# A change to a kernel

A Trainium2 kernel in Tile. Each change is traced through the code before it is run; then its result is given, and at the end why.

## The inputs

From the reference program:

~~~python
D_MODEL = 1024
BATCH = 1
SEQ = 256
DEPTH = 1
HG_HEADS = 8
HG_KEY_DIM = 128
HG_VAL_DIM = D_MODEL // HG_HEADS
HG_KEY = HG_HEADS * HG_KEY_DIM
HG_VAL = HG_HEADS * HG_VAL_DIM
HG_CHUNK = 64
SG_GROUPS = 8
SG_GROUP_DIM = 64
SG_WIDTH = SG_GROUPS * SG_GROUP_DIM
SG_CHUNK = 128
FFN_HIDDEN = ((8 * D_MODEL // 3 + 255) // 256) * 256
PLE_DIM = 256
EPS = 1e-6
IN_SPLITS = (HG_KEY, HG_KEY, HG_KEY, HG_VAL, HG_VAL, SG_WIDTH, SG_WIDTH, D_MODEL, D_MODEL)
N_IN = HG_KEY * 3 + HG_VAL * 2 + SG_WIDTH * 2 + D_MODEL * 2
HEAD_DIM_A = 64
N_HEADS_A = 8
WIDTH_A = N_HEADS_A * HEAD_DIM_A
DILATED_BRANCHES = ((128, 1), (512, 4), (2048, 16))
N_HEADS_B = 8
QK_NOPE_DIM = 64
QK_ROPE_DIM = 32
V_HEAD_DIM = 64
QK_HEAD_DIM_B = QK_NOPE_DIM + QK_ROPE_DIM
Q_LORA_RANK = 768
KV_LORA_RANK = 256
WIDTH_B = N_HEADS_B * V_HEAD_DIM
ROPE_THETA = 10000.0
MIX_WIDTH = WIDTH_A + WIDTH_B
D_FF = 4 * D_MODEL
REL_BUCKETS = 32
REL_MAX_DIST = 2048
Q_BLOCK = 128
IN_WIDTH = sum(IN_SPLITS_2)
def setup_inputs(seed=0):
    out = dict(first_inputs(seed))
    for name, value in second_inputs(seed + 1).items():
        if name != "x":
            out[name + "_2"] = value
    return out
def setup_inputs(seed=0):
    import zlib
    import numpy as np
    out = dict(_drawn_inputs(seed))
    spreads = {}
    factors = {'sg_ln_b': 5.306,
     'norm_mix_g_2': 5.322,
     'qnorm_a_g_2': 8.0,
     'knorm_a_g_2': 8.0,
     'cq_norm_g_2': 8.0,
     'ckv_norm_g_2': 8.0,
     'qnorm_b_g_2': 8.0,
     'knorm_b_g_2': 8.0,
     'norm_ffn_g_2': 5.669}
    for name, (base, spread) in spreads.items():
        noise = np.random.default_rng([zlib.crc32(name.encode()), seed]).standard_normal(out[name].shape)
        drawn = base * np.exp(spread * noise) if base else spread * noise
        out[name] = __import__('jax').numpy.asarray(drawn.astype(out[name].dtype))
    for name, factor in factors.items():
        out[name] = (out[name] * factor).astype(out[name].dtype)
    return out
~~~

## The kernel

This version passes the check below. Parts that the changes do not touch are left out, as marked.

~~~python
import math
from contextlib import ExitStack
import numpy as np
import concourse.bass as bass
import concourse.tile as tile
from concourse import mybir
from concourse._compat import with_exitstack
F32 = mybir.dt.float32
F32R = mybir.dt.float32r
BF16 = mybir.dt.bfloat16
I32 = mybir.dt.int32
U32 = mybir.dt.uint32
# ... lines 13 to 15 left out
PSUM = bass.MemoryType.PSUM
DRAM = bass.MemoryType.DRAM
P = 128
S = 256
NT = S // P
D = 1024
EPS = 1e-6
TINY = float(np.finfo(np.float32).tiny)
NEG = -1e30
# ... lines 25 to 27 left out
def cols(a, b, step=512, k0=0, k1=None):
    return [(c, min(step, b - c), k0, k1) for c in range(a, b, step)]
WEIGHTS = {
# ... lines 31 to 46 left out
    "w_uq_2": (768, cols(0, 768, 384)),
    "w_ukv_2": (256, cols(0, 1024)),
    "w_o_2": (1024, cols(0, 1024, 512, 4, 8) + cols(0, 1024, 512, 0, 4)),
# ... lines 50 to 52 left out
def units(name):
    k, blocks = WEIGHTS[name]
    out, off = {}, 0
    for c0, n, ka, kb in blocks:
        kb = kb or k // P
        for k0 in range(ka, kb, 1024 // n):
            nk = min(1024 // n, kb - k0)
            out.setdefault((c0, ka), []).append((off, k0, nk, n))
            off += P * nk * n
    return out
def packed(name, w):
    parts = []
    for (c0, _), pieces in units(name).items():
        for off, k0, nk, n in pieces:
            sub = w[k0 * P : (k0 + nk) * P, c0 : c0 + n].reshape(nk, P, n)
            parts.append(sub.transpose(1, 0, 2).reshape(-1))
    return np.concatenate(parts)
def t5_bucket(dist):
    dist = np.asarray(dist, dtype=np.int64)
    safe = np.maximum(dist, 1).astype(np.float32)
    large = 16 + (np.log(safe / 16) / math.log(2048 / 16) * 16).astype(np.int64)
    return np.where(dist < 16, dist, np.minimum(large, 31))
def constants():
    ident = np.eye(P, dtype=np.float32)
    flip = ident[::-1].copy()
    r = np.arange(P)
    masks = np.zeros((P, len(LEVELS), 64), np.uint32)
    for i, m in enumerate(LEVELS):
        a, b = r[:, None] % 64, r[None, :64]
        masks[:, i, :] = (a // (2 * m) == b // (2 * m)) & (a // m != b // m)
    inv = (1.0 / (np.float32(10000.0) ** (np.arange(0, 32, 2, dtype=np.float32) / np.float32(32)))).astype(np.float32)
    inv = np.broadcast_to(inv, (P, 16)).copy()
    d = 255 - np.arange(384)
    live = (d >= 0) & (d < S)
    mult = (d <= 128).astype(int) + ((d % 4 == 0) & (d <= 512)) + (d % 16 == 0)
    ok = live & (mult > 0)
    hot = np.zeros((33, 384), np.float32)
    b = t5_bucket(np.maximum(d, 0))
    hot[b[ok], np.nonzero(ok)[0]] = 1.0
    hot[32] = np.where(ok, np.log(np.maximum(mult, 1)), NEG).astype(np.float32)
    causal = np.where(r[None, :] <= r[:, None], 0.0, NEG).astype(np.float32)
    return {
        "c_f": np.concatenate([ident, flip, causal, inv], axis=1),
        "c_mask": masks.reshape(P, -1),
# ... lines 97 to 99 left out
def tile_kernel(ctx, tc, a, dbg=None):
    nc = tc.nc
    act = nc.scalar.activation
    ve = nc.vector
    def dump(name, ap):
        if dbg is not None and name in dbg:
            nc.gpsimd.dma_start(dbg[name], ap)
    const = ctx.enter_context(tc.tile_pool(name="const", bufs=1))
    wraw = ctx.enter_context(tc.tile_pool(name="wraw", bufs=5))
    whl = ctx.enter_context(tc.tile_pool(name="whl", bufs=5))
    small = ctx.enter_context(tc.tile_pool(name="small", bufs=2))
    slots = ctx.enter_context(tc.tile_pool(name="slots", bufs=12))
    psa = ctx.enter_context(tc.tile_pool(name="psa", bufs=5, space=PSUM))
    psm = ctx.enter_context(tc.tile_pool(name="psm", bufs=3, space=PSUM))
    uid = [0]
    def nm(s):
        uid[0] += 1
        return f"{s}_{uid[0]}"
    WOFF = 400
    def stream(name, c0, ka=0):
        out = []
        for off, k0, nk, n in units(name)[c0, ka]:
            w = nk * n
            with tc.high_priority(offset=WOFF):
                raw = wraw.tile([P, 1024], F32, tag="raw", name=nm("raw"))
                hi = whl.tile([P, 1024], F32R, tag="hi", name=nm("hi"))
                lo = whl.tile([P, 1024], F32R, tag="lo", name=nm("lo"))
                nc.sync.dma_start(raw[:, :w], a[name][off : off + P * w].rearrange("(p x) -> p x", p=P))
                split((hi[:, :w], lo[:, :w]), raw[:, :w])
            for i in range(nk):
                sl = slice(i * n, (i + 1) * n)
# ... lines 131 to 146 stand in the diff
        i0 = max(0, len(ws) - 8) if skew else len(ws)
        steps = [(i, t) for i in range(i0) for t in range(NT)]
        steps += [(i, t) for t in range(NT) for i in range(i0, len(ws))]
        for i, t in steps:
            kt, hi, lo, n = ws[i]
            st, sp = first and i == 0, last and i == len(ws) - 1
            xh, xl = (z[:, t * P : (t + 1) * P] for z in xT[kt])
            mm = nc.tensor.matmul(ps[t][:, :n], xh, hi, start=st, stop=False)
            if t and i == i0:
                tc.keep_in_program_order(mm)
            nc.tensor.matmul(ps[t][:, :n], xh, lo, start=False, stop=False)
            nc.tensor.matmul(ps[t][:, :n], xl, hi, start=False, stop=sp)
            if (t == NT - 1 or i >= i0) and i % 2:
                pump()
    def mm_feat(ws, xT, ps):
        n = ws[0][3]
        for i, (kt, hi, lo, _) in enumerate(ws):
            st, sp = i == 0, i == len(ws) - 1
            xh, xl = xT[kt]
            for m in range(n // P):
                o = ps[m // 2][:, (m % 2) * S : (m % 2 + 1) * S]
                sl = slice(m * P, (m + 1) * P)
# ... lines 169 to 173 left out
    def tok_block(name, c0, xT, skew=False):
        ps = [acc() for _ in range(NT)]
        mm_tok(stream(name, c0), xT, ps, skew)
        return ps
    def feat_block(name, c0, xT):
        n = units(name)[c0, 0][0][3]
        ps = [acc() for _ in range(n // 256)]
        mm_feat(stream(name, c0), xT, ps)
        return ps
    def slot(shape, dtype=F32, tag="b4"):
        return slots.tile(shape, dtype, tag=tag, name=nm("b"))
    def split(dst, src):
        return (
            act(dst[0], src, AF.Copy),
            ve.tensor_tensor(dst[1], src, dst[0].bitcast(F32), ALU.subtract),
        )
    def parts(kt, alloc=None):
        groups = []
        for k in range(0, kt, 4):
            n = min(4, kt - k)
            groups.append(tuple((alloc or slot)([P, n, S], F32R) for _ in range(2)))
        return groups, [tuple(z[:, k % 4] for z in groups[k // 4]) for k in range(kt)]
    def transpose_in(groups, src, t, g0, n):
        for i in range(0, n, 4):
            c = min(4, n - i)
            ps = psm.tile([P, 512], F32, tag="ms", name=nm("tp"))
            for j in range(c):
# ... lines 201 to 210 stand in the diff
        jk = small.tile([P, 1024], BF16, tag="jk", name=nm("jk"), bufs=1)
        act(jk[:, : x.shape[-1]], x, AF.Square, scale=float(width) ** -0.5, accum_out=ss)
    def rstd(pieces, width):
        ss = small.tile([P, 2], F32, tag="ss", name=nm("ss"), bufs=4)
        r = small.tile([P, 1], F32, tag="r1", name=nm("r"), bufs=6)
        sum_sq(pieces[0], width, ss[:, 0:1])
        nc.gpsimd.tensor_scalar(ss[:, 0:1], ss[:, 0:1], EPS, None, ALU.add)
        if len(pieces) == 2:
            sum_sq(pieces[1], width, ss[:, 1:2])
            nc.gpsimd.tensor_tensor(ss[:, 0:1], ss[:, 0:1], ss[:, 1:2], ALU.add)
        last[0] = nc.gpsimd.tensor_tensor(r, ss[:, 0:1], nhalf[:, 0:1], ALU.pow)
        return r
    def rows(*names):
        ns = [a[n].shape[0] for n in names]
        w = sum(ns)
        g = small.tile([P, 1024 if w > 256 else w], F32, tag="gb" if w > 256 else f"gb{w}", name=nm("g"))
        out, o = [], 0
        for name, n in zip(names, ns):
            with tc.high_priority(offset=900):
                nc.sync.dma_start(g[:, o : o + n], a[name].rearrange("(o n) -> o n", o=1).to_broadcast([P, n]))
            out.append(g[:, o : o + n])
            o += n
        return out if len(out) > 1 else out[0]
    HALF = [slice(j * 512, (j + 1) * 512) for j in range(2)]
    def crit():
        return tc.high_priority(offset=4000)
    def s512():
        return small.tile([P, 512], F32, tag="s512", name=nm("y"), bufs=3)
    def load_x():
        x = [slot([P, D]) for _ in range(NT)]
# ... lines 241 to 243 left out
    def scaled(x, r, g, t, groups):
        for j in range(2):
            y = s512()
            if r is None:
# ... lines 248 to 250 left out
            transpose_in(groups, y, t, j, 4)
    pre = ctx.enter_context(tc.tile_pool(name="pre", bufs=1))
    drp = ctx.enter_context(tc.tile_pool(name="drp", bufs=1, space=DRAM))
    plx = ctx.enter_context(ExitStack())
    plp = plx.enter_context(tc.tile_pool(name="plp", bufs=1))
    pw = [plp.tile([P, D], F32, name=f"pw{t}") for t in range(NT)]
    def ple_block(j):
        ps = tok_block("w_ple", 512 * j, pT)
        for t in range(NT):
            act(pw[t][:, HALF[j]], ps[t], AF.Copy)
    WOFF = 0
    with tc.high_priority(offset=10**6):
        x0 = load_x()
        g_row = small.tile([P, 1024], F32, tag="gb", name="g_row")[0:1]
        nc.scalar.dma_start(g_row, a["norm_mix_pre"].rearrange("(o n) -> o n", o=1))
        ident = const.tile([P, P], F32, name="ident")
        nc.scalar.dma_start(ident, a["c_f"][:, :P])
        praw = s512().rearrange("p (k s) -> p k s", k=2)
        nc.scalar.dma_start(praw, a["pT"].rearrange("(k p) s -> p k s", p=P))
        c_f = const.tile([P, 2 * P + 16], F32, name="c_f")
        nhalf = const.tile([P, 8], F32, name="nhalf")
        nc.gpsimd.memset(nhalf, -0.5)
        ones = const.tile([1, P], F32, name="ones")
        nc.gpsimd.memset(ones, 1.0)
        g0 = []
        for j in range(2):
            g0.append(acc())
            nc.tensor.matmul(g0[j], ones, g_row[:, HALF[j]], start=True, stop=True)
        hG, hT = parts(8)
        for t in range(NT):
            r = rstd([x0[t]], D)
            for j in range(2):
                y = s512()
                ve.scalar_tensor_tensor(y, x0[t][:, HALF[j]], r, g0[j], ALU.mult, ALU.mult)
                transpose_in(hG, y, t, j, 4)
        pG, pT = parts(2)
# ... lines 287 to 293 stand in the diff
    WOFF = 400
    flip = c_f[:, :P]
    causal = c_f[:, P : 2 * P]
    inv_freq = c_f[:, 2 * P :]
    lb = const.tile([P, 16], F32, name="lb")
    lb1 = const.tile([P, 16], F32, name="lb1")
    gam = fm[:, 0:16]
    mx = const.tile([P, 16], F32, name="mx")
    ve.tensor_tensor(mx, gam, gam, ALU.max)
    ve.tensor_tensor(mx, gam, mx, ALU.subtract)
    ex = const.tile([P, 16], F32, name="ex")
    act(ex, mx, AF.Exp)
    rx = const.tile([P, 16], F32, name="rx")
    ve.reciprocal(rx, ex)
    ve.tensor_tensor(ex, ex, rx, ALU.mult)
    ve.tensor_tensor(lb, ex, ex, ALU.subtract)
    ve.tensor_scalar(lb1, lb, -1.0, 1.0, ALU.mult, ALU.add)
    mix = ctx.enter_context(ExitStack())
    gla = mix.enter_context(tc.tile_pool(name="gla", bufs=2))
    def gla_inputs(grp):
        sets = []
        for i in range(2):
            sets.append((
                gla.tile([P, 4, 2, S], F32, tag="G", name=nm("G")),
                gla.tile([P, 2, 2, S], F32, tag="T0", name=nm("T0")),
                gla.tile([P, 2, S], F32, tag="q", name=nm("q")),
            ))
        ps = feat_block("w_in", grp * 512, hT)
        if grp == 0:
            ple_block(1)
        for i in range(2):
            q = sets[i][2]
            v = ps[i].rearrange("p (h s) -> p h s", h=2)
            sg = gla.tile([P, 2, S], F32, tag="sg", name=nm("sg"))
            act(sg, v, AF.Sigmoid)
            ve.tensor_tensor(q, v, sg, ALU.mult)
        for d in range(2):
            ps = feat_block("w_in", 1024 * (1 + d) + grp * 512, hT)
            for i in range(2):
                G, T0, q = sets[i]
                v = ps[i].rearrange("p (h s) -> p h s", h=2)
                sg = gla.tile([P, 2, S], F32, tag="sg", name=nm("sg"))
                act(T0[:, d], v, AF.Sigmoid)
                act(sg, v, AF.Sigmoid, scale=-1.0)
                for h in range(2):
                    c = d * 8 + grp * 4 + i * 2 + h
                    act(T0[:, d, h], T0[:, d, h], AF.Identity, scale=lb1[:, c : c + 1], bias=lb[:, c : c + 1])
                    act(G[:, 3 * d, h], sg[:, h], AF.Copy, scale=lb1[:, c : c + 1])
# ... lines 342 to 344 left out
    def mixed(G, arr, astep, h, start, m, size):
        base = G[:, arr, h, start : start + 1]
        dims = [list(base.ap[0]), [2 * m, size // (2 * m)], [astep * 2 * S + m, 2], [1, m]]
        return bass.AP(base.tensor, base.offset, dims)
    def at_blocks(AT, p0, p1, t0, n):
        base = AT[p0:p1, 0, 0, t0 : t0 + 1]
        return bass.AP(base.tensor, base.offset, [list(base.ap[0]), [2 * S + P, 2], [S, 2], [1, n]])
    def gla_scores(st3, AT):
        G, T, q = st3
        C = gla.tile([P, 4, 64], F32, tag="C", name=nm("C"))
        ks = gla.tile([P, 2, S], F32, tag="ks", name=nm("ks"), bufs=1)
        ve.tensor_tensor(ks, G[:, 0], G[:, 3], ALU.add)
        def scores(fn):
            ps = psm.tile([P, 4, 64], F32, tag="ms", name=nm("sc"))
# ... lines 359 to 367 left out
        def update(m):
            w = S // m
            for r in range(2):
# ... lines 371 to 374 left out
                dims, tdims = [list(base.ap[0]), [2 * S, 2]], [list(tb.ap[0]), [2 * w, 2]]
                if m == 64:
                    dims += [[S, 2], [1, m]]
# ... lines 378 to 385 left out
            Tn = gla.tile([P, 2, 2, w // 2], F32, tag=f"T{2 * m}", name=nm("T"), bufs=1)
# ... lines 387 to 391 left out
        ps = scores(lambda h, o, b: (at(ks, h, o, b), at(q, h, o, b)))
        act(C, ps, AF.Copy)
        yield
        for li, m in enumerate(LEVELS):
            kx = gla.tile([P, 2, S], F32, tag="kx", name=nm("kx"), bufs=2)
            act(kx.rearrange("p h (b r m) -> p (h b) r m", r=2, m=m), mixed(G, 0, 3, 0, 0, m, 2 * S), AF.Copy)
            ps = scores(lambda h, o, b: (at(kx, h, o, b), mixed(G, 1, 1, h, o + b, m, 64)))
            ve.copy_predicated(C, c_mask[:, li].unsqueeze(1).to_broadcast([P, 4, 64]), ps)
            T = update(m)
            yield
        ps = scores(lambda h, o, b: (G[:, 3 if b else 0, h, o + b : o + b + 64], G[:, 1 if b else 2, h, o + 64 - b : o + 128 - b]))
        for b in range(2):
            pr = slice(b * 64, (b + 1) * 64)
            act(at_blocks(AT, b * 64, b * 64 + 64, b * 64, 64), C[pr].rearrange("p (t h) x -> p t h x", t=2), AF.Copy)
            act(at_blocks(AT, b * 64, b * 64 + 64, 64 - b * 64, 64), ps[pr].rearrange("p (t h) x -> p t h x", t=2), AF.Copy)
        update(64)
        yield
        ps = psm.tile([P, 2, 2, P], F32, tag="ms", name=nm("sc"))
        for h in range(2):
            nc.tensor.matmul(ps[:, 0, h], G[:, 0, h, 0:P], G[:, 2, h, P:], start=True, stop=True)
# ... lines 412 to 422 stand in the diff
        for t in range(NT):
            po = psm.tile([P, 4, P], F32, tag="ms", name=nm("po"))
            for h in range(4):
                c = (grp * 4 + h) * P
                for s in range(NT):
                    nc.tensor.matmul(
                        po[:, h], ATs[h // 2][:, s, h % 2, t * P : (t + 1) * P], v_sb[s][:, c : c + P],
                        start=s == 0, stop=s == NT - 1,
                    )
            ss = small.tile([P, 4], F32, tag="sso", name=nm("ss"), bufs=2)
            for h in range(4):
                jk = small.tile([P, 1024], BF16, tag="jk", name=nm("jk"), bufs=1)
                act(jk[:, :P], po[:, h], AF.Square, scale=P ** -0.5, accum_out=ss[:, h : h + 1])
            r = power(ss, 4)
            for h in range(4):
                c = (grp * 4 + h) * P
                z = gz[t][:, c : c + P]
# ... lines 440 to 446 stand in the diff
        ps = tok_block("w_in", 3072 + 512 * j, hT)
        for t in range(NT):
            act(v_sb[t][:, HALF[j]], ps[t], AF.Copy)
    lng, lnb = rows("sg_ln_g", "sg_ln_b")
    swT = slot([P, 8, P])
    nc.gpsimd.dma_start(swT, a["sg_wT"].rearrange("p (g t) -> p g t", g=8))
    sv, u_sb = slot([P, NT, 512]), slot([P, NT, 512])
    ps = tok_block("w_in", 5632, hT)
    for t in range(NT):
        s0 = small.tile([P, 1], F32, tag="s0", name=nm("s0"))
        act(sv[:, t], ps[t], AF.Gelu, accum_out=s0)
        mu = small.tile([P, 1], F32, tag="mu", name=nm("mu"))
        nc.gpsimd.tensor_scalar(mu, s0, -1.0 / 512, None, ALU.mult)
        ve.tensor_scalar(sv[:, t], sv[:, t], mu, None, ALU.add)
        r = rstd([sv[:, t]], 512)
        ve.scalar_tensor_tensor(sv[:, t], sv[:, t], r, lng, ALU.mult, ALU.mult)
        ve.tensor_tensor(sv[:, t], sv[:, t], lnb, ALU.add)
    ps = tok_block("w_in", 5120, hT)
# ... lines 465 to 467 left out
    for gg in range(2):
        pg = psm.tile([P, 4, 2, 64], F32, tag="ms", name=nm("pg"))
        for g in range(4):
            gi = gg * 4 + g
            nc.tensor.matmul(pg[:, g], swT[:, gi], sv[:, :, gi * 64 : (gi + 1) * 64], start=True, stop=True)
        for g in range(4):
            gi = gg * 4 + g
            uu = u_sb[:, :, gi * 64 : (gi + 1) * 64]
            ve.scalar_tensor_tensor(uu, pg[:, g], fm[:, 16 + gi : 17 + gi], uu, ALU.add, ALU.mult)
# ... lines 477 to 479 left out
    sets1 = gla_inputs(1)
    hgn = rows("hg_norm")
    gz = [slot([P, D]) for _ in range(NT)]
    for j in range(2):
        ps = tok_block("w_in", 4096 + 512 * j, hT)
        for t in range(NT):
            z = gz[t][:, HALF[j]]
            sg = s512()
            act(sg, ps[t], AF.Sigmoid)
            ve.tensor_tensor(z, ps[t], sg, ALU.mult)
            ve.tensor_tensor(z, z, hgn[:, HALF[j]], ALU.mult)
        if j == 0:
# ... lines 492 to 498 stand in the diff
        for t in range(NT):
            act(m_b[t][:, HALF[j]], ps[t], AF.Sigmoid)
    for j in range(2):
        ps = tok_block("w_b", 512 * j, bT)
        for t in range(NT):
            z = m_b[t][:, HALF[j]]
            ve.tensor_tensor(z, ps[t], z, ALU.mult)
    sga = [slot([P, D]) for _ in range(NT)]
    for j in range(2):
        ps = tok_block("w_in", 6144 + 512 * j, hT)
        for t in range(NT):
            act(sga[t][:, HALF[j]], ps[t], AF.Sigmoid)
    drain()
    with crit():
        gla_out(AT1, 1)
# ... lines 514 to 521 left out
    for j in range(2):
        ps = tok_block("w_a", 512 * j, aT, skew=j == 1)
        with crit():
            for t in range(NT):
                z = sga[t][:, HALF[j]]
                ve.tensor_tensor(z, ps[t], z, ALU.mult)
                ve.tensor_tensor(z, z, m_b[t][:, HALF[j]], ALU.add)
                transpose_in(mG, z, t, j, 4)
    def residual_norm(xn, ps, x, g, t):
        r = rstd([ps[0][t], ps[1][t]], D)
        for j in range(2):
            z = xn[t][:, HALF[j]]
            ve.scalar_tensor_tensor(z, ps[j][t], r, g[:, HALF[j]], ALU.mult, ALU.mult)
            ve.tensor_tensor(z, z, x[t][:, HALF[j]], ALU.add)
    gpost = rows("norm_mix_post")
    ps = [tok_block("w_out", 512 * j, mT, skew=True) for j in range(2)]
    g2 = rows("norm_ffn_pre")
    x1 = [slot([P, D]) for _ in range(NT)]
    h2G, h2T = parts(8)
    with crit():
        for t in range(NT):
            residual_norm(x1, ps, x0, gpost, t)
# ... lines 544 to 550 stand in the diff
        nc.gpsimd.dma_start(pos_i, a["positions_2"].rearrange("(t p) -> p t", p=P))
        pos_f = pre.tile([P, NT], F32, name="pos_f")
        ve.tensor_copy(pos_f, pos_i)
        ang = pre.tile([P, NT, 16], F32, name="ang")
        for t in range(NT):
            ve.tensor_scalar(ang[:, t], inv_freq, pos_f[:, t : t + 1], None, ALU.mult)
        MAGIC = 12582912.0
        C1, C2 = 6.28125, 0.00193500518798828125
        C3 = 2.0 * math.pi - C1 - C2
        kk = pre.tile([P, NT, 16], F32, name="kk")
        ve.tensor_scalar(kk, ang, 1.0 / (2.0 * math.pi), MAGIC, ALU.mult, ALU.add)
        ve.tensor_scalar(kk, kk, -MAGIC, None, ALU.add)
        for c in (C1, C2, C3):
            ve.scalar_tensor_tensor(ang, kk, -c, ang, ALU.mult, ALU.add)
        PI = 3.1415925
        ve.tensor_scalar(kk, ang, math.pi / 2, None, ALU.is_gt)
        ve.tensor_scalar(trig[:, 0], ang, math.pi / 2, None, ALU.add)
        ve.scalar_tensor_tensor(trig[:, 0], kk, -2.0 * math.pi, trig[:, 0], ALU.mult, ALU.add)
# ... lines 569 to 574 stand in the diff
        nc.gpsimd.dma_start(rb[0:32], a["rel_bias_2"])
        hot = s512()[:33, :384]
        nc.gpsimd.dma_start(hot, a["c_hot"])
        yield
        pb = psm.tile([P, 512], F32, tag="ms", name="pb")
        nc.tensor.matmul(pb[:8, :384], rb, hot, start=True, stop=True)
        vec = s512()[:8, :384]
        act(vec, pb[:8, :384], AF.Copy)
        vd = drp.tile([8, 384], F32, name="vd")
        nc.gpsimd.dma_start(vd, vec)
        toe = [slot([P, 4, S]) for _ in range(2)]
        va = vd[:]
        for i in range(2):
            nc.gpsimd.dma_start(toe[i], bass.AP(va.tensor, va.offset + i * 4 * 384, [[1, P], [384, 4], [1, S]]))
        yield
        for i in range(4):
            pb = psm.tile([P, 512], F32, tag="ms", name=nm("pb"))
            nc.tensor.matmul(pb, flip, toe[i // 2][:, 2 * (i % 2) : 2 * (i % 2) + 2], start=True, stop=True)
            act(bias_a[:, 2 * i : 2 * i + 2], pb.rearrange("p (h s) -> p h s", h=2), AF.Copy)
    def hidden(pool, n_slots=0):
        left = [n_slots]
        def alloc(shape, dtype):
            left[0] -= 1
            return slot(shape, dtype) if left[0] >= 0 else pool.tile(shape, dtype, tag=nm("hid"), name=nm("hid"))
        return alloc
    ffx = ctx.enter_context(ExitStack())
    ffp = ffx.enter_context(tc.tile_pool(name="ffp", bufs=1))
    fft = ffx.enter_context(tc.tile_pool(name="fft", bufs=2))
    r2 = [rstd([x1[t]], D) for t in range(NT)]
    rep = ffp.tile([P, S], F32, name="rep")
    rep2 = rep.unsqueeze(1).to_broadcast([P, 2, S])
    hidG, hid = parts(FF1 // P, hidden(ffp))
    tabs = tables()
    for c0, n, _, _ in cols(0, FF1):
        if c0 == 0:
            pg = tok_block("w_gate", c0, h2T, skew=True)
            sgs = []
            for t in range(NT):
                sg, gt = fft.tile([P, 512], F32, tag="sg", name=nm("sg")), s512()
                act(sg, pg[t], AF.Sigmoid, scale=r2[t])
                act(gt, pg[t], AF.Copy, scale=r2[t])
                ve.tensor_tensor(sg, gt, sg, ALU.mult)
                sgs.append(sg)
            pu = tok_block("w_up", c0, h2T, skew=True)
# ... lines 619 to 621 left out
            for t in range(NT):
                pr = psm.tile([P, P], F32, tag="ms", name=nm("pr"))
                nc.tensor.matmul(pr, r2[t].to_broadcast([P, P]), ident, start=True, stop=True)
                act(rep[:, t * P : (t + 1) * P], pr, AF.Copy)
            continue
        if c0 >= 1024 and tabs is not None:
            with ExitStack() as es:
                for ins in (*marks, last[0]):
                    es.enter_context(tc.issue_after(ins.ins))
                next(tabs, None)
        pg = feat_block("w_gate", c0, h2T)
        sgs = []
        for i in range(n // 256):
# ... lines 635 to 639 left out
            sgs.append(sg.rearrange("p (k s) -> p k s", k=2))
# ... lines 641 to 646 left out
    gpost = rows("norm_ffn_post")
    ps = [tok_block("w_down", 512 * j, hid, skew=j == 1) for j in range(2)]
    x2 = [slot([P, D]) for _ in range(NT)]
# ... lines 650 to 656 left out
    gm2 = rows("norm_mix_g_2")
    x3 = [slot([P, D]) for _ in range(NT)]
    xG, xT = parts(8)
    ps = [tok_block("w_ple_gate", 512 * j, x2T, skew=True) for j in range(2)]
    with crit():
        for t in range(NT):
            for j in range(2):
                sg = s512()
                act(sg, ps[j][t], AF.Sigmoid)
                ve.tensor_tensor(sg, sg, pw[t][:, HALF[j]], ALU.mult)
                ve.tensor_tensor(x3[t][:, HALF[j]], sg, x2[t][:, HALF[j]], ALU.add)
            scaled(x3[t], None, gm2, t, xG)
    r3 = [rstd([x3[t]], D) for t in range(NT)]
    plx.close()
    atx = ctx.enter_context(ExitStack())
# ... lines 672 to 692 stand in the diff
            ve.scalar_tensor_tensor(ck, ck, r, gkv, ALU.mult, ALU.mult)
            transpose_in(cqG, cq, t, 0, 6)
            transpose_in(ckG, ck, t, 0, 2)
    def qkv_block(j):
        z = slot([P, NT, 512])
        ps = tok_block("w_in_2", 512 * j, xT)
# ... lines 699 to 742 stand in the diff
        nmx = small.tile([P, 8], F32, tag="nmx", name=nm("nmx"))
        den = small.tile([P, 8], F32, tag="den", name=nm("den"))
        rd = small.tile([P, 8], F32, tag="rd", name=nm("rd"))
        po = psm.tile([P, 4, P], F32, tag="ms", name=nm("po"))
        for h0 in range(0, 8, 2 * c):
            pair = [psm.tile([P, c, n], F32, tag="ms", name=nm("lg")) for _ in range(2)]
            for h in range(c):
# ... lines 750 to 833 stand in the diff
                ve.tensor_tensor(hx[t][:, HALF[j]], ps[j][t], x3[t][:, HALF[j]], ALU.add)
            scaled(hx[t], None, g3, t, h3G)
    atx.close()
    ffx = ctx.enter_context(ExitStack())
    ffp = ffx.enter_context(tc.tile_pool(name="ffq", bufs=1))
    fft = ffx.enter_context(tc.tile_pool(name="ffu", bufs=2))
    r4 = []
    for t in range(NT):
        r = rstd([hx[t]], D)
        rr = small.tile([P, 1], F32, tag="r1", name=nm("rr"), bufs=6)
        nc.gpsimd.tensor_tensor(rr, r, r, ALU.mult)
        r4.append(rr)
    hG, hid = parts(FF2 // P, hidden(ffp, 4))
    for c0, n, _, _ in cols(0, FF2):
        if c0 == 0:
            ps = tok_block("w_ff1_2", c0, h3T, skew=True)
# ... lines 850 to 855 left out
            continue
        ps = feat_block("w_ff1_2", c0, h3T)
# ... lines 858 to 862 left out
    for j in range(2):
        ps = tok_block("w_ff2_2", 512 * j, hid, skew=j == 1)
        for t in range(NT):
            y = s512()
            ve.scalar_tensor_tensor(y, ps[t], r4[t], hx[t][:, HALF[j]], ALU.mult, ALU.add)
            nc.scalar.dma_start(a["out"][t * P : (t + 1) * P, HALF[j]], y)
ROWS = (
    "norm_mix_pre", "hg_norm", "sg_ln_g", "sg_ln_b", "norm_mix_post", "norm_ffn_pre", "norm_ffn_post",
    "norm_mix_g_2", "qnorm_a_g_2", "knorm_a_g_2", "cq_norm_g_2", "ckv_norm_g_2", "qnorm_b_g_2",
    "knorm_b_g_2", "norm_ffn_g_2",
)
def laid_out(inputs):
    g = {k: np.asarray(v) for k, v in inputs.items()}
    out = {"x": g["x"].reshape(S, D), "pT": np.ascontiguousarray(g["p"].reshape(S, 256).T)}
    for name, (k, _) in WEIGHTS.items():
        out[name] = packed(name, g[name].reshape(k, -1))
# ... lines 879 to 884 stand in the diff
    out["rel_bias_2"] = g["rel_bias_2"]
    out.update(constants())
    return out
def kernel(**inputs):
    import concourse.bacc as _bacc
    from concourse.bass_utils import run_bass_kernel_spmd as _run
    nc = _bacc.Bacc("TRN2", target_bir_lowering=False, num_devices=1)
    arrays, args = {}, {}
    for name, v in laid_out(inputs).items():
        arrays[f"in_{name}_dram"] = v
        args[name] = nc.dram_tensor(f"in_{name}_dram", v.shape, mybir.dt.from_np(v.dtype), kind="ExternalInput").ap()
    args["out"] = nc.dram_tensor("out_0_dram", (S, D), F32, kind="ExternalOutput").ap()
# ... lines 897 to 899 left out
    return r.results[0]["out_0_dram"].reshape(1, S, D)
~~~

## The check

Each version is built for the chip and then run in the instruction-level simulator with its race detector on. The run must end, and the outputs must be finite and agree with the reference within bounds. A version can fail by a data race, a semaphore race, a deadlock, NaN or inf, wrong values, a read of memory that it has not written, or a refusal by the build. The simulator fills memory that was never written with NaN and refuses most reads of bytes that still belong to an earlier tile. Tile gives a tile its slot at its first write; tiles of one tag take their slots in the order in which the code first writes them, while other ready work may be reordered; a deadlock over slots is found when the kernel is built.

## Change 1, to the kernel above

~~~diff
--- before.py
+++ after.py
@@ -131,16 +131,19 @@
                 out.append((k0 + i, hi[:, sl], lo[:, sl], n))
         return out
     side, credit, last = [], [0.0, 1.0], [None, None]
+    def step():
+        if side:
+            g = side.pop(0)
+            if next(g, side) is not side:
+                side.append(g)
     def pump():
         credit[0] += credit[1]
         while credit[0] >= 1.0:
             credit[0] -= 1.0
-            if side and next(side[0], side) is side:
-                side.pop(0)
+            step()
     def drain():
         while side:
-            if next(side[0], side) is side:
-                side.pop(0)
+            step()
     def acc():
         return psa.tile([P, 512], F32, tag="acc", name=nm("acc"))
     def mm_tok(ws, xT, ps, skew=False, first=True, last=True):
@@ -201,10 +204,10 @@
                 nc.tensor.transpose(ps[:, j * P : (j + 1) * P], src[:, (i + j) * P : (i + j + 1) * P], ident)
             v = ps[:, : c * P].rearrange("p (k x) -> p k x", k=c)
             split([z[:, :, t * P : (t + 1) * P] for z in groups[g0 + i // 4]], v)
-    def power(ms, w):
+    def power(ms, w, eps=EPS, more=0.0):
         e = small.tile([P, w], F32, tag=f"e{w}", name=nm("e"), bufs=4)
-        r = small.tile([P, w], F32, tag=f"r{w}", name=nm("r"), bufs=4)
-        nc.gpsimd.tensor_scalar(e, ms, EPS, None, ALU.add)
+        r = small.tile([P, w], F32, tag=f"r{w}", name=nm("r"), bufs=8)
+        nc.gpsimd.tensor_scalar(e, ms, more, eps, ALU.add, ALU.add)
         nc.gpsimd.tensor_tensor(r, e, nhalf[:, :w], ALU.pow)
         return r
     def sum_sq(x, width, ss):
@@ -287,7 +290,7 @@
         split(pG[0], praw)
         ple_block(0)
         nc.sync.dma_start(c_f, a["c_f"][:, P:])
-        fm = const.tile([P, 24], F32, name="fm")
+        fm = const.tile([P, 28], F32, name="fm")
         nc.sync.dma_start(fm, a["fm"])
         c_mask = const.tile([P, len(LEVELS), 64], U32, name="c_mask")
         nc.sync.dma_start(c_mask, a["c_mask"].rearrange("p (l x) -> p l x", l=len(LEVELS)))
@@ -412,11 +415,6 @@
             nc.tensor.matmul(ps[:, 1, h], G[:, 3, h, P:], G[:, 1, h, 0:P], start=True, stop=True)
         base = AT[:, 0, 0, P : P + 1]
         act(bass.AP(base.tensor, base.offset, [list(base.ap[0]), [2 * S - P, 2], [S, 2], [1, P]]), ps, AF.Copy)
-    def both(a, b):
-        for _ in zip(a, b):
-            yield
-        for g in (a, b):
-            yield from g
     def gla_at():
         return gla.tile([P, 2, 2, S], F32, tag="AT", name=nm("AT"), bufs=3)
     def gla_out(ATs, grp):
@@ -440,7 +438,7 @@
                 ve.scalar_tensor_tensor(z, po[:, h], r[:, h : h + 1], z, ALU.mult, ALU.mult)
     sets0 = gla_inputs(0)
     AT0, AT1 = [gla_at() for _ in range(2)], []
-    side.append(both(*(gla_scores(s, A) for s, A in zip(sets0, AT0))))
+    side.extend(gla_scores(s, A) for s, A in zip(sets0, AT0))
     credit[:] = [0.0, 0.4]
     v_sb = [slot([P, D]) for _ in range(NT)]
     for j in range(2):
@@ -492,7 +490,7 @@
             drain()
             gla_out(AT0, 0)
             AT1 += [gla_at() for _ in range(2)]
-            side.append(both(*(gla_scores(s, A) for s, A in zip(sets1, AT1))))
+            side.extend(gla_scores(s, A) for s, A in zip(sets1, AT1))
     m_b = [slot([P, D]) for _ in range(NT)]
     for j in range(2):
         ps = tok_block("w_in", 7168 + 512 * j, hT)
@@ -544,7 +542,8 @@
             scaled(x1[t], None, g2, t, h2G)
     mix.close()
     trig = pre.tile([P, 2, NT, 16], F32, name="trig")
-    cos, sin = trig[:, 0], trig[:, 1]
+    rot_g = pre.tile([P, 2, 2, 2, NT, 16], F32, name="rot_g")
+    gain = pre.tile([P, 2], F32, name="gain")
     bias_a = pre.tile([P, 8, S], F32, name="bias_a")
     def tables():
         pos_i = pre.tile([P, NT], I32, name="pos_i")
@@ -569,6 +568,13 @@
         ve.tensor_copy(trig[:, 1], ang)
         ve.tensor_scalar(trig, trig, PI, -PI, ALU.min, ALU.max)
         act(trig, trig, AF.Sin)
+        for d, name in enumerate(("qnorm_b_g_2", "knorm_b_g_2")):
+            g = rows(name)
+            for i in range(2):
+                gi = g[:, 64 + 16 * i : 80 + 16 * i].unsqueeze(1).unsqueeze(1).to_broadcast([P, 2, NT, 16])
+                ve.tensor_tensor(rot_g[:, d, i], trig, gi, ALU.mult)
+        for i in range(2):
+            ve.tensor_tensor(gain[:, i : i + 1], fm[:, 24 + 2 * i : 25 + 2 * i], fm[:, 25 + 2 * i : 26 + 2 * i], ALU.mult)
         yield
         rb = pre.tile([33, 8], F32, name="rb")
         ve.memset(rb[32:33], 1.0)
@@ -672,21 +678,24 @@
     atp = atx.enter_context(tc.tile_pool(name="atp", bufs=1))
     att = atx.enter_context(tc.tile_pool(name="att", bufs=2))
     gq, gkv = rows("cq_norm_g_2"), rows("ckv_norm_g_2")
-    qg, kg, qga, kga = (rows(n) for n in ("qnorm_b_g_2", "knorm_b_g_2", "qnorm_a_g_2", "knorm_a_g_2"))
     def q8(shape, dtype):
         return att.tile(shape, dtype, tag="q8", name=nm("q8"), bufs=2)
-    cs = [atp.tile([P, 1056], F32, name=f"cs{t}") for t in range(NT)]
+    cs = att.tile([P, NT, 1024], F32, tag="L1", name="cs", bufs=1)
+    kr = atp.tile([P, NT, 32], F32, name="kr")
     for i in range(3):
         ps = tok_block("w_in_2", 1536 + 352 * i, xT, skew=i == 0)
         for t in range(NT):
-            act(cs[t][:, 352 * i : 352 * (i + 1)], ps[t][:, :352], AF.Copy, scale=r3[t])
+            n = 352 if i < 2 else 320
+            act(cs[:, t, 352 * i : 352 * i + n], ps[t][:, :n], AF.Copy, scale=r3[t])
+            if i == 2:
+                act(kr[:, t], ps[t][:, 320:352], AF.Copy, scale=r3[t])
     cq8 = [q8([P, 6, S], F32R) for _ in range(2)]
     cqG = [[z[:, 0:4] for z in cq8], [z[:, 4:6] for z in cq8]]
     cqT = [tuple(z[:, k] for z in cq8) for k in range(6)]
     ckG, ckT = parts(2, lambda sh, dt: atp.tile(sh, dt, tag=nm("ck"), name=nm("ck")))
     with crit():
         for t in range(NT):
-            cq, ck = cs[t][:, :768], cs[t][:, 768:1024]
+            cq, ck = cs[:, t, :768], cs[:, t, 768:]
             r = rstd([cq], 768)
             ve.scalar_tensor_tensor(cq, cq, r, gq, ALU.mult, ALU.mult)
             r = rstd([ck], 256)
@@ -699,44 +708,24 @@
         for t in range(NT):
             act(z[:, t], ps[t], AF.Copy, scale=r3[t])
         return z
-    qa = qkv_block(0)
-    qb = atp.tile([P, NT, 8, 96], F32, name="qb")
-    for j in range(2):
-        ps = tok_block("w_uq_2", 384 * j, cqT)
-        for t in range(NT):
-            act(qb[:, t, 4 * j : 4 * j + 4], ps[t][:, :384].rearrange("p (h d) -> p h d", h=4), AF.Copy)
-    kb = atp.tile([P, NT, 8, 96], F32, name="kb")
-    vb = slot([P, NT, 8, 64])
-    for j in range(2):
-        ps = tok_block("w_ukv_2", 512 * j, ckT)
-        for t in range(NT):
-            v = ps[t].rearrange("p (h x) -> p h x", h=4)
-            act(kb[:, t, 4 * j : 4 * j + 4, 0:64], v[:, :, 0:64], AF.Copy)
-            ve.tensor_copy(vb[:, t, 4 * j : 4 * j + 4], v[:, :, 64:])
-    def bc(ap, h, n):
+    def by_head(ap, h, n):
         return ap.unsqueeze(1).to_broadcast([P, h, n])
-    def head_sums(x, w, scale):
+    def head_rstd(x, w, eps, more=0.0, scale=1.0):
         sq = att.tile([P, 8, w], F32, tag="sq", name=nm("sq"), bufs=1)
         act(sq, x, AF.Square, scale=scale)
         ss = small.tile([P, 8], F32, tag="ss8", name=nm("ss"), bufs=4)
         ve.tensor_reduce(ss, sq, axis=AX.X, op=ALU.add)
-        return ss
-    def rope(dst, src, t, h):
-        c, s = bc(cos[:, t], h, 16), bc(sin[:, t], h, 16)
-        t1 = att.tile([P, h, 16], F32, tag=f"t1{h}", name=nm("t1"), bufs=1)
-        t2 = att.tile([P, h, 16], F32, tag=f"t2{h}", name=nm("t2"), bufs=1)
-        a1, a2 = src[:, :, 0:16], src[:, :, 16:32]
-        ve.tensor_tensor(t1, a1, s, ALU.mult)
-        ve.tensor_tensor(t2, a2, s, ALU.mult)
-        ve.tensor_tensor(dst[:, :, 0:16], a1, c, ALU.mult)
-        ve.tensor_tensor(dst[:, :, 16:32], a2, c, ALU.mult)
-        ve.tensor_tensor(dst[:, :, 0:16], dst[:, :, 0:16], t2, ALU.subtract)
-        ve.tensor_tensor(dst[:, :, 16:32], dst[:, :, 16:32], t1, ALU.add)
-    def scale_heads(x, r, g, w):
-        ve.tensor_tensor(x, x, r.unsqueeze(2).to_broadcast([P, 8, w]), ALU.mult)
-        if g is not None:
-            ve.tensor_tensor(x, x, bc(g, 8, w), ALU.mult)
-    def attend(logits_of, v, bias, t, groups, g0):
+        return power(ss, 8, eps, more)
+    def rotate(x, d, t, h):
+        tmp = att.tile([P, 4, h, 16], F32, tag=f"rot{h}", name=nm("rot"), bufs=1)
+        for i in range(2):
+            for c in range(2):
+                ve.tensor_tensor(
+                    tmp[:, 2 * i + c], x[:, :, 16 * i : 16 * i + 16], by_head(rot_g[:, d, i, c, t], h, 16), ALU.mult
+                )
+        ve.tensor_tensor(x[:, :, :16], tmp[:, 0], tmp[:, 3], ALU.subtract)
+        ve.tensor_tensor(x[:, :, 16:], tmp[:, 2], tmp[:, 1], ALU.add)
+    def attend(logits_of, v, t, rq, bias, groups, g0):
         n = (t + 1) * P
         L = att.tile([P, 8, n], F32, tag=f"L{t}", name=nm("L"), bufs=1)
         c = 4 // (t + 1)
@@ -750,84 +739,126 @@
                 for e in range(2):
                     logits_of(h0 + 2 * h + e, t, pair[e][:, h])
             for e in range(2):
-                bias(L, pair[e], slice(h0 + e, h0 + 2 * c, 2), c, t)
+                hs = slice(h0 + e, h0 + 2 * c, 2)
+                if bias is None:
+                    ve.tensor_tensor(L[:, hs, t * P :], pair[e][:, :, t * P :], by_head(causal, c, P), ALU.add)
+                    if t:
+                        act(L[:, hs, :P], pair[e][:, :, :P], AF.Copy)
+                    continue
+                for h in range(c):
+                    i = h0 + 2 * h + e
+                    ve.scalar_tensor_tensor(
+                        L[:, i], pair[e][:, h], rq[:, i : i + 1], bias[:, i, (1 - t) * P :], ALU.mult, ALU.add
+                    )
+            if h0 % 4 == 2 or c == 4:
+                yield
         for h0 in range(0, 8, 4):
             hs = slice(h0, h0 + 4)
             ve.tensor_reduce(nmx[:, hs], L[:, hs], axis=AX.X, op=ALU.max)
-            ve.tensor_scalar(nmx[:, hs], nmx[:, hs], -1.0, None, ALU.mult)
+            if bias is None:
+                ve.scalar_tensor_tensor(nmx[:, hs], nmx[:, hs], -1.0, rq[:, hs], ALU.mult, ALU.mult)
+            else:
+                ve.tensor_scalar(nmx[:, hs], nmx[:, hs], -1.0, None, ALU.mult)
             for h in range(h0, h0 + 4):
-                act(L[:, h], L[:, h], AF.Exp, bias=nmx[:, h : h + 1], accum_out=den[:, h : h + 1])
+                sc = rq[:, h : h + 1] if bias is None else 1.0
+                act(L[:, h], L[:, h], AF.Exp, bias=nmx[:, h : h + 1], scale=sc, accum_out=den[:, h : h + 1])
             ve.reciprocal(rd[:, hs], den[:, hs])
             for h in range(h0, h0 + 4):
                 ve.tensor_scalar(L[:, h], L[:, h], rd[:, h : h + 1], None, ALU.mult)
+            yield
             PT = att.tile([P, t + 1, 4, P], F32, tag="PT", name=nm("PT"), bufs=2)
             for s in range(t + 1):
                 pp = psm.tile([P, 4, P], F32, tag="ms", name=nm("pp"))
                 for h in range(4):
                     nc.tensor.transpose(pp[:, h], L[:, h0 + h, s * P : (s + 1) * P], ident)
                 act(PT[:, s], pp, AF.Copy)
+            yield
             for h in range(h0, h0 + 4):
                 e = (h % 2) * 64
                 o = po[e : e + 64, h // 2]
                 for s in range(t + 1):
                     nc.tensor.matmul(o, v(s, h), PT[:, s, h - h0], start=s == 0, stop=s == t, tile_position=(0, e))
         split([z[:, :, t * P : (t + 1) * P] for z in groups[g0]], po)
+        yield
+    qa = qkv_block(0)
+    qb = atp.tile([P, NT, 8, 96], F32, name="qb")
+    for j in range(2):
+        ps = tok_block("w_uq_2", 384 * j, cqT)
+        for t in range(NT):
+            act(qb[:, t, 4 * j : 4 * j + 4], ps[t][:, :384].rearrange("p (h d) -> p h d", h=4), AF.Copy)
+    kb = atp.tile([P, NT, 8, 96], F32, name="kb")
+    vb = slot([P, NT, 8, 64])
+    for j in range(2):
+        ps = tok_block("w_ukv_2", 512 * j, ckT)
+        for t in range(NT):
+            v = ps[t].rearrange("p (h x) -> p h x", h=4)
+            act(kb[:, t, 4 * j : 4 * j + 4, 0:64], v[:, :, 0:64], AF.Copy)
+            act(vb[:, t, 4 * j : 4 * j + 4], v[:, :, 64:], AF.Copy)
     oG, oT = parts(8)
     qbT, kbT = q8([96, 8, S], F32), q8([96, 8, S], F32)
-    for t in range(NT):
-        r = power(head_sums(qb[:, t], 96, 96 ** -0.5), 8)
-        scale_heads(qb[:, t], r, qg, 96)
-        rot = att.tile([P, 8, 32], F32, tag="rot", name=nm("rot"), bufs=1)
-        rope(rot, qb[:, t, :, 64:], t, 8)
-        ve.tensor_copy(qb[:, t, :, 64:], rot)
-        ve.tensor_copy(kb[:, t, :, 64:], bc(cs[t][:, 1024:], 8, 32))
-        r = power(head_sums(kb[:, t], 96, 96 ** -0.5), 8)
-        scale_heads(kb[:, t], r, kg, 96)
-        rot = att.tile([P, 8, 32], F32, tag="rot", name=nm("rot"), bufs=1)
-        rope(rot, kb[:, t, :, 64:], t, 8)
-        ve.tensor_copy(kb[:, t, :, 64:], rot)
-        for z, zT in ((qb, qbT), (kb, kbT)):
-            for h4 in range(2):
-                ps = psm.tile([P, 4, P], F32, tag="ms", name=nm("tp"))
-                for h in range(4):
-                    nc.tensor.transpose(ps[:96, h], z[:, t, h4 * 4 + h, :], ident)
-                act(zT[:, h4 * 4 : h4 * 4 + 4, t * P : (t + 1) * P], ps[:96], AF.Copy)
-    def logits_b(h, t, o):
-        nc.tensor.matmul(o, qbT[:, h, t * P : (t + 1) * P], kbT[:, h, : (t + 1) * P], start=True, stop=True)
-    def bias_of_b(L, ps, h, c, t):
-        sc = 1.0 / math.sqrt(96)
-        ve.scalar_tensor_tensor(L[:, h, t * P :], ps[:, :, t * P :], sc, bc(causal, c, P), ALU.mult, ALU.add)
-        if t:
-            act(L[:, h, :P], ps[:, :, :P], AF.Copy, scale=sc)
-    for t in range(NT):
-        attend(logits_b, lambda s, h: vb[:, s, h], bias_of_b, t, oG, 1)
+    def latent():
+        rqs = []
+        for t in range(NT):
+            rqs.append(head_rstd(qb[:, t], 96, 96 * EPS))
+            rotate(qb[:, t, :, 64:], 0, t, 8)
+            yield
+            sr = small.tile([P, 1], F32, tag="sr", name=nm("sr"))
+            sum_sq(kr[:, t], 96, sr)
+            rk = head_rstd(kb[:, t, :, :64], 64, EPS, sr, 96 ** -0.5)
+            rotate(kr[:, t : t + 1], 1, t, 1)
+            rb = rk.unsqueeze(2)
+            ve.tensor_tensor(kb[:, t, :, 64:], by_head(kr[:, t], 8, 32), rb.to_broadcast([P, 8, 32]), ALU.mult)
+            ve.tensor_tensor(kb[:, t, :, :64], kb[:, t, :, :64], rb.to_broadcast([P, 8, 64]), ALU.mult)
+            yield
+            for z, zT, sc in ((qb, qbT, 1.0), (kb, kbT, gain[:96, 1:2])):
+                for h4 in range(2):
+                    ps = psm.tile([P, 4, P], F32, tag="ms", name=nm("tp"))
+                    for h in range(4):
+                        nc.tensor.transpose(ps[:96, h], z[:, t, h4 * 4 + h, :], ident)
+                    act(zT[:, h4 * 4 : h4 * 4 + 4, t * P : (t + 1) * P], ps[:96], AF.Copy, scale=sc)
+                yield
+        def logits(h, t, o):
+            nc.tensor.matmul(o, qbT[:, h, t * P : (t + 1) * P], kbT[:, h, : (t + 1) * P], start=True, stop=True)
+        for t in range(NT):
+            yield from attend(logits, lambda s, h: vb[:, s, h], t, rqs[t], None, oG, 1)
+    qaT, kaT = atp.tile([P, 4, S], F32, name="qaT"), atp.tile([P, 4, S], F32, name="kaT")
+    def to_feat(z, zT, t, sc):
+        ps = psm.tile([P, 4, P], F32, tag="ms", name=nm("tp"))
+        for k in range(4):
+            nc.tensor.transpose(ps[:, k], z[:, t, k * P : (k + 1) * P], ident)
+        act(zT[:, :, t * P : (t + 1) * P], ps, AF.Copy, scale=sc)
+    def dilated_q():
+        for t in range(NT):
+            to_feat(qa, qaT, t, 1.0)
+            rqa.append(head_rstd(qa[:, t].rearrange("p (h d) -> p h d", h=8), 64, 64 * EPS))
+            yield
+    def dilated():
+        for t in range(NT):
+            x = ka[:, t].rearrange("p (h d) -> p h d", h=8)
+            r = head_rstd(x, 64, EPS, 0.0, 0.125)
+            ve.tensor_tensor(x, x, r.unsqueeze(2).to_broadcast([P, 8, 64]), ALU.mult)
+            to_feat(ka, kaT, t, gain[:, 0:1])
+            yield
+        def logits(h, t, o):
+            r = slice((h % 2) * 64, (h % 2) * 64 + 64)
+            nc.tensor.matmul(o, qaT[r, h // 2, t * P : (t + 1) * P], kaT[r, h // 2, : (t + 1) * P], start=True, stop=True)
+        for t in range(NT):
+            yield from attend(logits, lambda s, h: va[:, s, h * 64 : (h + 1) * 64], t, rqa[t], bias_a, oG, 0)
+    rqa = []
+    credit[:] = [0.0, 2.0]
+    side.extend([latent(), dilated_q()])
     ka = qkv_block(1)
-    qaT, kaT = slot([P, 4, S]), slot([P, 4, S])
-    for t in range(NT):
-        for z, g, zT in ((qa, qga, qaT), (ka, kga, kaT)):
-            x = z[:, t].rearrange("p (h d) -> p h d", h=8)
-            r = power(head_sums(x, 64, 0.125), 8)
-            scale_heads(x, r, g, 64)
-            ps = psm.tile([P, 4, P], F32, tag="ms", name=nm("tp"))
-            for k in range(4):
-                nc.tensor.transpose(ps[:, k], z[:, t, k * P : (k + 1) * P], ident)
-            act(zT[:, :, t * P : (t + 1) * P], ps, AF.Copy)
-    def logits_a(h, t, o):
-        r = slice((h % 2) * 64, (h % 2) * 64 + 64)
-        nc.tensor.matmul(o, qaT[r, h // 2, t * P : (t + 1) * P], kaT[r, h // 2, : (t + 1) * P], start=True, stop=True)
-    def bias_of_a(L, ps, h, c, t):
-        ve.scalar_tensor_tensor(L[:, h], ps, 0.125, bias_a[:, h, (1 - t) * P :], ALU.mult, ALU.add)
-    va_ = qkv_block(2)
-    for t in range(NT):
-        attend(logits_a, lambda s, h: va_[:, s, h * 64 : (h + 1) * 64], bias_of_a, t, oG, 0)
+    va = qkv_block(2)
+    side.append(dilated())
     ps = [[acc() for _ in range(NT)] for _ in range(2)]
     for j in range(2):
         mm_tok(stream("w_o_2", 512 * j, 4), oT, ps[j], last=False)
+    drain()
     g3 = rows("norm_ffn_g_2")
     hx = [slot([P, D]) for _ in range(NT)]
     h3G, h3T = parts(8)
     for j in range(2):
-        mm_tok(stream("w_o_2", 512 * j, 0), oT, ps[j], skew=True, first=False)
+        mm_tok(stream("w_o_2", 512 * j, 0), oT, ps[j], skew=j == 1, first=False)
     with crit():
         for t in range(NT):
             for j in range(2):
@@ -879,6 +910,9 @@
     for name in ROWS:
         out[name] = g[name].reshape(-1)
     fm = [g["lb_gamma_fwd"].reshape(8, P).T, g["lb_gamma_bwd"].reshape(8, P).T, g["sg_b"].reshape(8, P).T]
+    for name, n in (("qnorm_a_g_2", 64), ("knorm_a_g_2", 64), ("qnorm_b_g_2", 64), ("knorm_b_g_2", 64)):
+        v = g[name].reshape(-1)[:n]
+        fm.append(np.concatenate([v, v if "_a_" in name else np.ones(P - n, v.dtype)]).reshape(P, 1))
     out["fm"] = np.ascontiguousarray(np.concatenate(fm, axis=1))
     out["sg_wT"] = np.ascontiguousarray(g["sg_w"].reshape(8, P, P).transpose(2, 0, 1)).reshape(P, -1)
     out["positions_2"] = g["positions_2"].reshape(-1)
~~~

### Trace

1. Hunks in order.
 - `step`/`pump`/`drain`: `side` becomes round robin.
 - `power`: takes `eps`, `more`; tag `r{w}` gets 8 buffers.
 - `fm`: 24 to 28 columns.
 - `both` removed; `side.extend` used twice.
 - `rot_g` and `gain`: new in `pre`, filled in `tables`.
 - `cs`: one tile under tag `L1`; `kr` new in `atp`.
 - Head norms, `rotate` and `attend` rewritten; `attend` becomes a generator.
 - `latent`, `dilated_q`, `dilated` are pushed on `side`, with `credit[:] = [0.0, 2.0]`, and a `drain()` after the first `w_o_2` passes.
 - `laid_out` appends four gain columns to `fm`.

2. Round robin in `step`. `g = side.pop(0)`, then `if next(g, side) is not side: side.append(g)`. A generator that yields `None` goes to the back; one that ends returns the sentinel and drops out. For the two `gla_scores` generators this gives the same alternation as the removed `both`, and `drain()` stands before `gla_out` in both places. The scheduling order there is sound.

3. `power`. `tensor_scalar(e, ms, more, eps, ALU.add, ALU.add)` on GpSimd has SBUF operands only: `sr` is [P, 1] in `small`, the other scalar is an immediate. Live `r8` tiles are two in `rqs`, two `rk`, two in `rqa`, two in `dilated`: eight for eight buffers. No shortage.

4. `fm` and `gain`. The columns are 8 + 8 + 8 + 4 = 28, matching the tile. `gain[:, i]` is `fm[24+2i] * fm[25+2i]`: the a-pair for `i = 0`, the b-pair for `i = 1`. The b columns hold 64 gains and then 64 ones, so `gain[:96, 1:2]` leaves rows 64 to 95 unscaled, where `rot_g` has already applied the rope gains. In `rotate`, `tmp` slices 0..3 are a1·cos·g1, a1·sin·g1, a2·cos·g2, a2·sin·g2; `tmp0 - tmp3` and `tmp2 + tmp1` are the rotation. The algebra holds.

5. `eps` scaling. For q, `head_rstd(qb, 96, 96 * EPS)` gives (sum + 96·EPS)^-0.5, which is rstd/sqrt(96), so the logit scale is folded in. For k, the 64-wide sum is scaled by 1/96 and `sr` adds the rope share. For the dilated branch 64·EPS folds 1/8. Values agree.

6. `cs` in tag `L1`: [P, 2, 1024] F32 is 8 KiB, and `L` for t = 1 is [P, 8, 256], also 8 KiB. The last reads of `cs` are the transposes of `cq` and `ck`, before any `attend`. With one buffer the later `L` waits for release. This closes.

7. PSUM slots of tag `ms`, three. `po` gets its slot at its first matmul, after the logits of its t. Could two interleaved `attend` generators need four? Two `po` and one `pp` make three; one `po` and one `pair` make three. Pairs with two `po` would need a generator to hold `po` while in its own logits, and the split at the end of each t releases it first. The `L0`/`L1` tags with one buffer would matter only if both generators were at the same t. That depends on their pace, counted next.

8. Pace of `latent`. Question: is it finished before `mm_tok(stream("w_o_2", 512 * j, 4), oT, ps[j], last=False)`? Those matmuls read `xT[kt]` for kt = 4..7, which is `oG[1]`. Its only writer is `split([z[:, :, t * P : (t + 1) * P] for z in groups[g0]], po)` with `g0 = 1`, called from `latent`. The old code called `attend(..., oG, 1)` for both t inline, well before this line. Now only pumps advance it.

9. Yields of `latent`. The first loop has, per t, one after q, one after k, and one for each of the two `z` entries: 4, so 8 for both t. `attend` at t = 0: `c = 4`, h0 runs over 0 only, and `c == 4` yields once; the two h0 groups yield twice each, 4; the final one after `split`: 6 in all, numbers 9 to 14. At t = 1: `c = 2`, h0 is 0 and 4, `h0 % 4 == 2` is never true, so no logits yield; 4 + 1 = 5, numbers 15 to 19. The split for t = 0 is issued by the 14th call, that for t = 1 by the 19th.

10. Steps supplied. `ka = qkv_block(1)` calls `tok_block` with `skew` False, so `i0 = len(ws) = 8` (1024 rows of `w_in_2` over `xT` of eight tiles) and every step is (i, t) with i < 8. The pump condition `(t == NT - 1 or i >= i0) and i % 2` holds for t = 1, i = 1, 3, 5, 7: four pumps. Each adds 2.0 credits, thus two calls of `step`: eight steps. `va = qkv_block(2)` gives eight more. The WEIGHTS row of `w_in_2` is left out, but one `tok_block` call starts and stops the whole accumulation, so it must cover all eight k tiles.

11. Round robin by hand. First block: L1, Q1, L2, Q2, L3, Q3 (the third call ends `dilated_q`, which has two yields), L4, L5. Second block: L6 to L13. So `latent` stands at its 13th yield, that is t = 0, h0 = 4, just after the `PT` copies. The matmuls for heads 4..7, the `split` for t = 0 and the whole of t = 1 have not been emitted.

12. Does anything finish it before the read? After `va` come `side.append(dilated())`, the `acc()` allocations and the loop over `mm_tok`. `drain()` stands after that loop. Inside `mm_tok` for j = 0 the first matmul is i = 0, t = 0, reading `oT[4]`; the first pump comes only after i = 1, t = 1. By then k tiles 4 and 5 have been read for both t. That pump gives L14 and D1, so the first write to `oG[1]` is emitted after these reads. By the second pump L15 is reached; the t = 1 half is still unwritten.

13. Can ordering be repaired by the scheduler? Dependencies follow the order in which the code issues accesses; a read issued before the write is at most a write-after-read, so the write is held behind the reads. At its first access the `oG[1]` pair has been written by nothing, and its slot in `slots`, tag `b4`, is given only at a first write. The bytes are never-written or still another tile's.

14. Step 7's remainder: when `dilated` starts, `latent` has seven calls left, and `dilated` reaches its t = 1 logits only at its ninth call, so `L1` is free by then. Group 0 of `oT` is read after `drain()`, so it is safe.

15. Weighing. The rewritten norms, gains and PSUM slots hold. The first matmuls of `w_o_2` with ka = 4 are issued while the generator filling `oG[1]` is six yields short of its last split; this is certain by count on every schedule. A NaN result or a stop over the missing slot would be only another face of the same read. The forecast is a refusal as a read of unwritten memory.

Verdict before the run: it reads memory that it has not written, or goes out of bounds (chance of passing: 6 in 100).

### Result

The version read memory that it had not written, or went out of bounds.

~~~text
RuntimeError: Attempt to read data for sbuf tensor b_1039_5742 (id: 880) accessed memory that's potentially conflicting with
  - b_855_4910 (line 187, id: 728)
~~~

## Trying a fix

Step 12 found it. The message's line 187 is the `return slots.tile(...)` in `slot`; `b_1039_5742` is likely an `oG[1]` tile read for `w_o_2`, its bytes last held by `b_855_4910`. `latent` must end before those reads; draining before `side.append(dilated())` leaves `dilated` overlapped.

~~~diff
--- before.py
+++ after.py
@@ -850,4 +850,5 @@
     ka = qkv_block(1)
     va = qkv_block(2)
+    drain()
     side.append(dilated())
     ps = [[acc() for _ in range(NT)] for _ in range(2)]
~~~

The drain issues the six remaining yields of `latent`, so both splits into `oG[1]` precede the first `w_o_2` matmul. `dilated` then runs alone, with at most one `po` and one `pair` in tag `ms`. Tag `b4` holds `x3`, `xG`, `qa`, `vb`, `ka`, `va` and `oG[1]`: twelve tiles; `oG[0]` follows once `xG` is released. The rewritten algebra has not yet been compared with the reference, which is the main remaining risk. Chance of passing: 86 in 100.

The patched version passed the check.

The pass confirms the order fault, and no second fault showed. The patch cures it: by the `drain()`, `dilated_q` has ended, so only `latent` remains in `side`. What goes is the interleaving of its last six yields with `dilated`, four of which change 1 issued within the first `w_o_2` passes and two in the later `drain()`; `dilated` keeps its own overlap with those passes. The later `drain()` guards `oG[0]`. The patched version was not run on a chip.

## Why change 1 failed

The rule comes from the code and the stated check: accesses depend in issue order, and a tile owns its slot only from its first write. The original was protected by calling `attend` inline for both `t` ahead of the `w_o_2` loop. On a chip (not run) the code settles it: these matmuls would multiply another tile's data into the projection, so harm follows.

The trace in hindsight. Steps 8 to 12 decided it, by finding the sole writer of `oG[1]` and counting its calls; they hold on a recount.

Step 2's "same alternation as the removed `both`" holds for order only: one `next` on `both` advanced both generators through `zip`, while one `step()` advances one of them, so at the unchanged credit of 0.4 each pump issues on average half as much while both generators are unfinished; `drain()` before `gla_out` finishes whatever the pumps leave.

Step 10 rests on the left-out `w_in_2` row, inferred from `start`, `stop` and the eight tiles of `xT`; the result agrees. The message settles step 13's choice between unwritten bytes and another tile's: the latter. The patched version's pass fits steps 3 to 6, whose values no earlier run had reached to the end. It does not test what steps 7 and 14 say of two interleaved `attend` generators, because the patch ends `latent` before `dilated` starts.

To carry over. When inline work that writes a tile becomes a generator advanced by pumps, count the calls to its last write against its share of the steps supplied before the first read; where that share falls short, the remaining calls to that write must still be issued ahead of that read, for example by a drain.
